# A change to a kernel

A Trainium2 kernel in raw Bass for eight cores. Each change is traced through the code before it is run; then its result is given, and at the end why.

## The inputs

From the reference program:

~~~python
D_MODEL = 1024
BATCH = 16
SEQ = 2048
DEPTH = 1
CHUNK = 64
Q_BLOCK = 128
NORM_EPS = 1e-6
NEG_INF = -1e30
DIFF_HEAD_DIM = 64
DIFF_HEADS = D_MODEL // (2 * DIFF_HEAD_DIM)
DIFF_V_DIM = 2 * DIFF_HEAD_DIM
DIFF_ROT_DIM = DIFF_HEAD_DIM // 4
ROPE_THETA = 500000.0
MLA_HEADS = 8
MLA_NOPE_DIM = 64
MLA_ROPE_DIM = 32
MLA_V_DIM = 64
MLA_Q_LORA = 3 * D_MODEL // 8
MLA_KV_LORA = D_MODEL // 4
MLA_ROPE_THETA = 10000.0
FFN_HIDDEN = ((8 * D_MODEL + 3 * 256 - 1) // (3 * 256)) * 256
PLE_DIM = 256
IN_SPLITS = (
    2 * DIFF_HEADS * DIFF_HEAD_DIM,
    2 * DIFF_HEADS * DIFF_HEAD_DIM,
    DIFF_HEADS * DIFF_V_DIM,
    MLA_Q_LORA,
    MLA_KV_LORA,
    MLA_ROPE_DIM,
    D_MODEL,
    D_MODEL,
)
IN_COLS = sum(IN_SPLITS)
IN_SPLIT_POINTS = [int(c) for c in np.cumsum(IN_SPLITS)[:-1]]
def setup_inputs(seed: int = 0) -> dict:
    key = jax.random.key(seed)
    ks = jax.random.split(key, 32)
    f32 = jnp.float32
    def nrm(k, shape, scale):
        return jax.random.normal(k, shape, f32) * scale
    def gain(k, shape):
        return 1.0 + 0.05 * jax.random.normal(k, shape, f32)
    L, D = DEPTH, D_MODEL
    return {
        "x": nrm(ks[0], (BATCH, SEQ, D), 1.0),
        "p": nrm(ks[1], (DEPTH, BATCH, SEQ, PLE_DIM), 1.0),
        "attn_norm": gain(ks[2], (L, D)),
        "w_in": nrm(ks[3], (L, D, IN_COLS), D ** -0.5),
        "b_gate": nrm(ks[4], (L, 2, D), 0.1),
        "lam_q1": nrm(ks[5], (L, DIFF_HEAD_DIM), 0.1),
        "lam_k1": nrm(ks[6], (L, DIFF_HEAD_DIM), 0.1),
        "lam_q2": nrm(ks[7], (L, DIFF_HEAD_DIM), 0.1),
        "lam_k2": nrm(ks[8], (L, DIFF_HEAD_DIM), 0.1),
        "diff_subln": gain(ks[9], (L, DIFF_V_DIM)),
        "w_o_diff": nrm(ks[10], (L, DIFF_HEADS * DIFF_V_DIM, D), (DIFF_HEADS * DIFF_V_DIM) ** -0.5),
        "q_norm": gain(ks[11], (L, MLA_Q_LORA)),
        "w_uq": nrm(ks[12], (L, MLA_Q_LORA, MLA_HEADS * (MLA_NOPE_DIM + MLA_ROPE_DIM)), MLA_Q_LORA ** -0.5),
        "kv_norm": gain(ks[13], (L, MLA_KV_LORA)),
        "w_ukv": nrm(ks[14], (L, MLA_KV_LORA, MLA_HEADS * (MLA_NOPE_DIM + MLA_V_DIM)), MLA_KV_LORA ** -0.5),
        "w_o_mla": nrm(ks[15], (L, MLA_HEADS * MLA_V_DIM, D), (MLA_HEADS * MLA_V_DIM) ** -0.5),
        "w_out": nrm(ks[16], (L, D, D), D ** -0.5),
        "ffn_norm": gain(ks[17], (L, D)),
        "w_ffn_gate": nrm(ks[18], (L, D, FFN_HIDDEN), D ** -0.5),
        "w_ffn_up": nrm(ks[19], (L, D, FFN_HIDDEN), D ** -0.5),
        "w_ffn_down": nrm(ks[20], (L, FFN_HIDDEN, D), FFN_HIDDEN ** -0.5),
        "ple_norm": gain(ks[21], (L, D)),
        "w_ple_gate": nrm(ks[22], (L, D, D), D ** -0.5),
        "b_ple_gate": nrm(ks[23], (L, D), 0.1),
        "w_ple": nrm(ks[24], (L, PLE_DIM, D), PLE_DIM ** -0.5),
        "final_norm": gain(ks[25], (D,)),
    }
~~~

## The kernel

This version passes the check below. Parts that the changes do not touch are left out, as marked.

~~~python
import math
from contextlib import ExitStack
import numpy as np
import ml_dtypes
import concourse.bass as bass
import concourse.mybir as mybir
from concourse.bass_utils import run_bass_kernel_spmd
F32 = mybir.dt.float32
BF16 = mybir.dt.bfloat16
AF = mybir.ActivationFunctionType
ALU = mybir.AluOpType
AX = mybir.AxisListType
NCORES = 8
SEQ_PER_CORE = 2
SQ = 2048
D = 1024
NT = 16
NB = 4
# ... lines 19 to 29 left out
TRP = 7
# ... lines 31 to 35 left out
        self.filled = [0] * len(SPANS)
        self.at = {}
        self.user = {}
    def begin(self, key, r, counted=True):
        before = sorted({self.user[b] for b in SPANS[r] if b in self.user})
        self.n[r] += 1
        self.filled[r] += counted
        self.at[key] = (r, self.filled[r], self.n[r])
# ... lines 44 to 46 left out
def build_program(nseq=SEQ_PER_CORE):
# ... lines 48 to 82 left out
    with G:
        arena = G.enter_context(nc.sbuf_tensor("arena", [128, 207872 // 2], BF16))
        abase = nc.lookup_mloc(arena).addr
        def at(name, off, shape, dt):
            return nc.alloc_sbuf_tensor_at(name, list(shape), dt, offset=abase + off)
        off = 0
        def const(name, shape, dt):
            nonlocal off
            size = 4 if dt == F32 else 2
            for d in shape[1:]:
                size *= d
            t = at(name, off, shape, dt)
            off += (size + 63) // 64 * 64
            return t
        ident = const("ident_s", [128, 128], BF16)
        ones = const("ones", [128, 128], BF16)
        pdm = const("pdm", [128, 128], BF16)
        pmm = const("pmm", [128, 128], BF16)
        maskl = const("maskl", [128, 128], BF16)
# ... lines 102 to 108 stand in the diff
        stat = const("stat", [128, 64], F32)
        fstat = const("fstat", [128, 64], F32)
        rcs = const("rcs", [128, 16], F32)
        rvt = const("rvt", [128, 16], F32)
        lnv = const("lnv", [128, 16], F32)
        nstat = const("nstat", [128, 64], F32)
        wslot = [const("wslot%d" % i, [128, WS], BF16) for i in range(3)]
        neglam = lsm[:, 5:6]
        R0 = off
        KB = 1024
        x1 = at("x1", R0, [128, NT, D], F32)
        odT = at("odT", R0, [128, 8, SQ], BF16)
        latT = odT
        omT = at("omT", R0 + 32 * KB, [128, 4, SQ], BF16)
        Ct = at("Ct", R0 + 48 * KB, [128, SQ], F32)
        St = at("St", R0 + 56 * KB, [128, SQ], F32)
# ... lines 125 to 135 stand in the diff
            size = 4 if dt == F32 else 2
            for d in shape[1:]:
                size *= d
            t = at(name, z, shape, dt)
            z += (size + 63) // 64 * 64
            return t
        Vbuf = zat("Vbuf", [128, 8704], BF16)
        QT = [zat("QT%d" % i, [128, SQ], BF16) for i in range(2)]
        KT = [zat("KT%d" % i, [128, SQ], BF16) for i in range(2)]
        pt = [zat("pt%d" % i, [128, 1024], BF16) for i in range(6)]
        ubf = [zat("ubf%d" % i, [128, 512], BF16) for i in range(2)]
        rt1 = [zat("rt1%d" % i, [128, 512], F32) for i in range(2)]
# ... lines 148 to 153 left out
        sqs = [[Vbuf[:, (5 * i + j) * 512:(5 * i + j + 1) * 512] for j in range(5)] for i in range(2)]
        lnt = [pt[i][:].bitcast(F32) for i in range(2)]
        rqt = [pt[2 + i][:].bitcast(F32) for i in range(2)]
        Vm = Vbuf[:, 0:16 * 8 * 66].rearrange("p (t h d) -> p t h d", t=16, h=8)
        Vd = Vbuf[:, 0:16 * 4 * 130].rearrange("p (t h d) -> p t h d", t=16, h=4)
        mgT = at("mgT", R0 + 96 * KB, [128, 8, SQ], BF16)
        mc = [[at("mc%d%d" % (k, i), R0 + 128 * KB + 2048 * (4 * i + k), [128, 512], F32) for k in range(4)]
              for i in range(2)]
        xsD = [at("xsD%d" % i, R0 + (64 + 4 * i) * KB, [128, D], F32) for i in range(2)]
        h2T = at("h2T", R0 + 128 * KB, [128, 8, SQ], BF16)
        gbcE = at("gbcE", R0 + 72 * KB, [128, D], F32)
        hnE = [at("hnE%d" % i, R0 + (76 + 2 * i) * KB, [128, D], BF16) for i in range(2)]
        junkE = at("junkE", R0 + 80 * KB, [128, D], BF16)
        hid = at("hid", R0 + 64 * KB, [128, NF, 1024], BF16)
# ... lines 168 to 181 stand in the diff
        junks = {"A": junkA, "E": junkE, "G": junkN}
        NORM = {"A": 0, "E": 1, "G": 2}
        psum = G.enter_context(nc.psum_tensor("ps", [128, 4096], F32))
        ptr_bf = psum[:, 3584:4096].bitcast(BF16)
        accd = psum[:, 2048:3584].rearrange("p (b n) -> p b n", b=3)[:, :, 0:387].rearrange("p b (k d) -> p b k d", k=3)
        def bk(b):
            return psum[:, b * 512:(b + 1) * 512]
# ... lines 189 to 194 left out
        full = [sem("full%d" % i) for i in range(11)]
        back = [sem("back%d" % i) for i in range(11)]
        wfull = [sem("wfull%d" % i) for i in range(3)]
        d_const = sem("d_const")
        d_gbc = sem("d_gbc")
        d_xsA = [sem("d_xsA%d" % i) for i in range(3)]
# ... lines 201 to 203 left out
        d_tab = sem("d_tab")
        d_bbc = sem("d_bbc")
        d_y = [sem("d_y%d" % i) for i in range(2)]
# ... lines 207 to 215 left out
        l_sq = sem("l_sq")
# ... lines 217 to 229 left out
        B = Banks()
# ... lines 231 to 233 left out
        w_last = {}
# ... lines 235 to 286 left out
        GROUPS = (("m", tuple(range(8))), ("d", tuple(range(4))), ("d", tuple(range(4, 8))))
# ... lines 288 to 296 left out
        def order(g):
# ... lines 298 to 300 left out
            rounds, queue, sums, odns, fins = [], [], [], [], []
# ... lines 302 to 312 left out
            while (i + 1) * size < len(st) or av * size < len(st) or queue or sums or odns:
# ... lines 314 to 326 left out
                middle = [("sum", h_, qt) for r, h_, qt in sums if r <= i] + [("odn", h_, qt) for r, h_, qt in odns if r <= i]
                fins += [(i + 1, h_, qt) for r, h_, qt in odns if r <= i]
                odns = [x for x in odns if x[0] > i] + [(i + 1, h_, qt) for r, h_, qt in sums if r <= i]
                sums = [x for x in sums if x[0] > i]
                for k in meets:
                    if st[k][3]:
                        if kind == "m":
                            fins.append((i + 2, st[k][0], st[k][1]))
                        else:
                            sums.append((i + 1, st[k][0], st[k][1]))
                two = [x for _ in range(2 if kind == "m" and len(queue) > 12 else 1) for x in piece(i)]
                rounds.append((first, begun, one, meets, middle, two))
# ... lines 339 to 344 stand in the diff
            def use(key, b, counted=True):
                for r, n in B.begin(key, b, counted):
                    e.wait_ge(back[r], n)
            def wait_w(key):
                slot, count, _ = loads[key]
                e.wait_ge(wfull[slot], count)
            def transposes(key, s, st, t):
                T = (s * 3 + NORM[st]) * NT + t
                use(key, TRP)
                e.wait_ge(n_hn, T + 1)
                src = hns[st][t % 2]
                for c in range(8):
# ... lines 357 to 365 stand in the diff
            def group(out, pairs, done, first=None):
                n = len(pairs)
# ... lines 368 to 376 stand in the diff
                    e.matmul(bk(4)[64:96, :], lhsT=pmm[64:96, 64:96], rhs=ubf[tb % 2][64:96, :], start=True,
                             stop=True).then_inc(full[4], 1)
                    for n, js in enumerate(((0, 1, 2), (3, 4))):
# ... lines 380 to 405 stand in the diff
                wait_w(("mla", s))
                for t in range(NT):
                    b = 4 + t % 3
                    use(("vm", s, t), b)
                    if t == 0:
                        for j in (3, 4):
                            wait_tile(("lat", s, NB - 1, j))
                    group(bk(b), [(latT[:, 3 + c, t * 128:(t + 1) * 128], wv[:, c, :]) for c in range(2)], full[b])
# ... lines 414 to 430 left out
            def finish(s, kind, h, qt):
# ... lines 432 to 436 left out
                if kind == "m":
                    ro = 64 * (h % 2)
                    wait_tile(("acc", s, "m", h, qt))
                    for i in range(4):
                        ins = e.transpose(out=out[ro:ro + 64, i * 128:(i + 1) * 128], in_=omn[n % 2][:, i, :],
                                          identity=ident[:])
                else:
                    e.wait_ge(f_out, n + 1)
                    for i in range(4):
                        ins = e.transpose(out=out[:, i * 128:(i + 1) * 128], in_=odn[n % 2][:, i, :],
                                          identity=ident[:])
                ins.then_inc(full[b], 1)
            def beside(s, kind, what):
# ... lines 450 to 452 left out
                elif what[0] == "mp":
                    _, h, tb = what
                    cs = slice(tb * 512, (tb + 1) * 512)
                    wuq, wkn, _ = w_mla(s)
# ... lines 457 to 465 left out
                elif what[0] == "mr":
                    _, h, tb = what
# ... lines 468 to 470 left out
                    e.matmul(bk(b)[0:96, :], lhsT=pmm[0:96, 0:96], rhs=ubf[nu % 2][0:96, :], start=True,
                             stop=True).then_inc(full[b], 1)
                    nu += 1
                elif what[0] == "dp":
                    _, h, tb, n, part = what
                    cs = slice(tb * 512, (tb + 1) * 512)
# ... lines 477 to 482 left out
                    for c in range(4 * part, 4 * part + 4):
                        ins = e.matmul(bk(b), lhsT=wx[:, c, :], rhs=hT[:, c, cs], start=c == 0, stop=c == 7)
# ... lines 485 to 487 left out
                else:
                    _, h, tb, n = what
# ... lines 490 to 494 left out
            def pe_attn(s, g):
# ... lines 496 to 501 left out
                def score(k):
                    h, qt, _, _, tiles = st[k]
# ... lines 504 to 508 left out
                    for kt, q0, col in tiles:
                        for m in range(1 if kind == "m" else 2):
# ... lines 511 to 513 left out
                            ins = e.matmul(out, lhsT=KT[sl][rows, kt * 128:(kt + 1) * 128],
                                           rhs=QT[sl][rows, qt * 512 + q0:(qt + 1) * 512], start=True, stop=not diag,
                                           skip_group_check=True)
                            if diag and kind == "m":
                                ins = masked(out, rows, 0)
                        if diag and kind == "d":
                            for m in range(2):
                                ins = masked(pair(r)[:, 512 * m + col:512 * m + 512], slice(64 * m, 64 * m + 64), 0)
                    ins.then_inc(full[r], 1)
                def meet(k):
                    h, qt, first, last, tiles = st[k]
# ... lines 525 to 533 left out
                    for kt, q0, col in tiles:
                        for m in range(1 if kind == "m" else 2):
                            for qi in range(q0 // 128, 4):
# ... lines 537 to 541 left out
                                ins = e.matmul(out, lhsT=p[:, c0:c0 + 128], rhs=vv, start=begin, stop=True,
# ... lines 543 to 555 left out
            def pe_c(s):
                k = 0
                for j in range(8):
                    wga, wgb, wod, wom = w_c(s, j)
                    wait_w(("c", s, j))
                    for tb in range(NB):
                        cs = slice(tb * 512, (tb + 1) * 512)
# ... lines 563 to 588 left out
            def pe_f(s):
                k = 0
                for half in range(2):
                    for fb in range(11):
                        wg, wu = w_gu(s, half, fb)
                        wait_w(("gu", s, half, fb))
                        for fc in range(2):
                            for tbh in range(2):
                                tb = 2 * half + tbh
                                cs = slice(tb * 512, (tb + 1) * 512)
# ... lines 599 to 611 left out
                    for nq in range(4):
                        (wd,) = parts(("dn", s, half, nq), (NF, 256))
                        wait_w(("dn", s, half, nq))
                        for tl in range(8):
                            if nq == 0 and tl % 4 == 0:
                                wait_tile(("gu", s, half, 10, 1, tl // 4, 1))
# ... lines 618 to 627 left out
            def p_transposes(s, q):
# ... lines 629 to 631 left out
                for c in range(2):
                    for t in range(4):
                        ins = e.transpose(out=ptr_bf[:, (4 * c + t) * 128:(4 * c + t + 1) * 128],
                                          in_=pb[:, 4 * q + t, c * 128:(c + 1) * 128], identity=ident[:])
                ins.then_inc(full[TRP], 1)
            def pe_g(s):
# ... lines 638 to 640 left out
                for t in range(NT):
                    ts_ = slice(t * 128, (t + 1) * 128)
                    wait_tile(("nG", s, t))
                    for nh in range(2):
# ... lines 645 to 647 left out
                        group(bk(b), [(ones[:], bhl[:, nh * 512:(nh + 1) * 512])] +
                              [(h2g[t % 2][:, c, :], wpg[:, c, :]) for c in range(8)], full[b])
                        b = RING[(k + 1) % 7]
                        k += 2
                        use(("pl", s, t, nh), b)
                        wait_tile(("pt", s, t // 4))
                        group(bk(b), [(pT[:, c, ts_], wpl[:, c, :]) for c in range(2)], full[b])
                    if t + 2 < NT:
                        transposes(("nG", s, t + 2), s, "G", t + 2)
                for nh in range(2):
                    w_last[("pg", s, nh)] = B.at[("pl", s, NT - 1, nh)][:2]
# ... lines 659 to 666 stand in the diff
                    pe_vd(s, g)
                    pe_attn(s, 1 + g)
                pe_c(s)
                pe_d(s)
                pe_f(s)
                pe_g(s)
        def act_prog(e):
            own = 0
            def filled(key):
                b, n, _ = B.at[key]
                e.wait_ge(full[b], n)
                return b
            def gone(key):
                b, _, n = B.at[key]
                e.wait_ge(back[b], n)
            def norm_out(st, s, t, out):
                b = filled(("n" + st, s, t))
                e.activation(out=out, in_=ptr_bf.rearrange("p (c t) -> p c t", c=8), func=AF.Copy).then_inc(back[b], 1)
            def squares(s, st, t):
                T = (s * 3 + NORM[st]) * NT + t
                if T >= 16:
                    e.wait_ge(n_hn, T - 15)
                if T:
                    e.wait_ge(n_sq, T)
# ... lines 691 to 707 stand in the diff
                        e.wait_ge(l_tab, s * NB + tb - 1)
                    for n, nrm in enumerate((384.0, 256.0)):
                        b = filled(("ssq", s, tb, n))
                        e.activation(out=lnt[n], in_=bk(b)[:, 0:512], func=AF.Ln, scale=1.0 / nrm,
                                     bias=EPS).then_inc(back[b], 1)
                    b = filled(("ssv", s, tb))
                    e.activation(out=lnv[:, 4 * tb:4 * tb + 4], in_=bk(b)[:, 0:4], func=AF.Ln, scale=1.0 / 256.0,
                                 bias=EPS).then_inc(back[b], 1)
                    gone(("ssv", s, tb))
                    e.activation(out=rqt[tb % 2], in_=lnt[0], func=AF.Exp, scale=-0.5).then_inc(l_rms, 1)
                    e.activation(out=rkv[:, tb * 512:(tb + 1) * 512], in_=lnt[1], func=AF.Exp, scale=-0.5).then_inc(l_rms, 1)
# ... lines 719 to 730 stand in the diff
                    b = filled(("vm", s, t))
                    e.activation(out=Vm[:, t, :, 0:64], in_=bk(b).rearrange("p (h d) -> p h d", h=8), func=AF.Copy,
                                 scale=rvt[:, t:t + 1]).then_inc(back[b], 1)
            def act_attn(s, g):
                kind, _ = GROUPS[g]
                for k, (h, qt, _, _, tiles) in enumerate(ST[g], step0(s, g)):
                    r = filled(("sc", k))
# ... lines 738 to 745 left out
                    e.activation(out=p, in_=sc, func=AF.Exp, scale=SC_M if kind == "m" else SC_D).then_inc(back[r], 1)
            def act_vd(s, g):
                for t in range(0, NT, 2):
                    b = filled(("vd", s, g, t))
                    e.activation(out=Vd[:, t, :, 0:128], in_=bk(b).rearrange("p (h d) -> p h d", h=4),
                                 func=AF.Copy).then_inc(back[b], 1)
            def act_c(s):
                for j in range(8):
                    for tb in range(NB):
# ... lines 755 to 757 left out
                        for n in range(2):
                            b = filled(("c", s, j, tb, n))
                            e.activation(out=mc[K % 2][n][:], in_=bk(b), func=AF.Sigmoid,
                                         bias=vecs[:, 8 * n + j:8 * n + j + 1]).then_inc(back[b], 1)
            def act_f(s):
                before = []
                for half in range(2):
                    for fb in range(11):
                        for fc in range(2):
                            for tbh in range(2):
# ... lines 768 to 770 left out
                                e.activation(out=sg[len(before) % 3][:], in_=bk(b), func=AF.Silu).then_inc(back[b], 1)
# ... lines 772 to 774 left out
            def final_squares(s, t):
# ... lines 776 to 782 left out
                e.activation(out=junkY[:], in_=x1[:, t, :], func=AF.Square, accum_out=stat[:, c:c + 1]).then_inc(q_sq, 1)
            def act_g(s):
# ... lines 785 to 790 left out
                for t in range(NT):
                    for nh in range(2):
# ... lines 793 to 796 left out
                        e.activation(out=gt[n % 3][:], in_=bk(b), func=AF.Sigmoid).then_inc(back[b], 1)
                    if t:
                        final_squares(s, t - 1)
                    if t + 3 < NT:
                        gone(("dn", s, (t + 3) // 8, 3, (t + 3) % 8))
                        squares(s, "G", t + 3)
                    if t + 2 < NT:
                        norm_out("G", s, t + 2, h2g[t % 2][:])
                final_squares(s, NT - 1)
            e.wait_ge(c_lam, 1)
# ... lines 807 to 821 stand in the diff
            own = 0
            def filled(key):
                b, n, _ = B.at[key]
                e.wait_ge(full[b], n)
                return b
            def gone(key):
                b, _, n = B.at[key]
                e.wait_ge(back[b], n)
            def chain(ins):
                nonlocal own
                own += 1
                ins.then_inc(vs, 1)
                e.wait_ge(vs, own)
            def normed(s, st, t):
                T = (s * 3 + NORM[st]) * NT + t
                c = 4 * (T % 16)
                e.wait_ge(n_rstd, T + 1)
                if t >= 2:
                    filled(("n" + st, s, t - 2))
                e.scalar_tensor_tensor(out=hns[st][t % 2][:], in0=xsA[t % 3][:] if st == "A" else x1[:, t, :],
                                       scalar=nstat[:, c + 2:c + 3], in1=gbc[st][:], op0=ALU.mult,
                                       op1=ALU.mult).then_inc(n_hn, 1)
            def norm_out(st, s, t, dst):
# ... lines 845 to 858 stand in the diff
                    b = filled(("krp", s, tb))
                    gone(("lat", s, tb, 5))
                    for i in range(2):
                        ins = e.tensor_tensor(out=KT[i][rr, cs], in0=bk(b)[rr, :], in1=rt1[tb % 2][rr, :], op=ALU.add)
                    ins.then_inc(back[b], 1)
                    e.wait_ge(l_rms, (s * NB + tb) * 3 + 1)
# ... lines 865 to 885 stand in the diff
                filled(("ssv", s, NB - 1))
                e.wait_ge(l_rms, (s + 1) * NB * 3)
                e.memset(Vm[:, :, :, 64:65], 1.0).then_inc(v_one, 1)
                for t in range(1, NT, 2):
                    b = filled(("vm", s, t))
                    e.tensor_scalar(out=Vm[:, t, :, 0:64], in0=bk(b).rearrange("p (h d) -> p h d", h=8),
                                    scalar1=rvt[:, t:t + 1], scalar2=None, op0=ALU.mult).then_inc(back[b], 1)
            nu = 0
            def finish(s, kind, h, qt):
                b = filled(("fin", s, kind, h, qt))
                src = bk(b).bitcast(BF16)
                qs = slice(qt * 512, (qt + 1) * 512)
                if kind == "m":
                    ro = 64 * (h % 2)
                    e.tensor_copy(out=omT[ro:ro + 64, h // 2, qs], in_=src[ro:ro + 64, 0:512]).then_inc(back[b], 1)
                else:
                    e.tensor_scalar(out=odT[:, h, qs], in0=src[:, 0:512], scalar1=vecs[:, 21:22], scalar2=None,
                                    op0=ALU.mult).then_inc(back[b], 1)
            def beside(s, kind, what):
# ... lines 905 to 907 left out
                elif what[0] == "mp":
                    _, h, tb = what
                    cs = slice(tb * 512, (tb + 1) * 512)
                    b = filled(("kn", s, h, tb))
                    e.tensor_tensor(out=KT[h % 2][0:64, cs], in0=bk(b)[0:64, :], in1=rkv[0:64, cs],
                                    op=ALU.mult).then_inc(back[b], 1)
                    b = filled(("uq", s, h, tb))
                    e.tensor_tensor(out=ubf[nu % 2][0:96, :], in0=bk(b)[0:96, :], in1=St[0:96, cs], op=ALU.mult)
                    e.tensor_tensor(out=rt1[nu % 2][0:96, :], in0=bk(b)[0:96, :], in1=Ct[0:96, cs],
                                    op=ALU.mult).then_inc(back[b], 1)
                elif what[0] == "mr":
                    _, h, tb = what
                    cs = slice(tb * 512, (tb + 1) * 512)
                    b = filled(("mr", s, h, tb))
                    gone(("uq", s, h, tb))
                    e.tensor_tensor(out=QT[h % 2][0:96, cs], in0=bk(b)[0:96, :], in1=rt1[nu % 2][0:96, :],
                                    op=ALU.add).then_inc(back[b], 1)
                    nu += 1
                elif what[0] == "dp":
                    _, h, tb, n, part = what
                    if part:
                        cs = slice(tb * 512, (tb + 1) * 512)
                        b = filled(("dp", s, h, tb, n))
                        if (h, tb, n) == (0, 0, 0):
                            e.wait_ge(d_tab, (4 * s + 4) * 16)
                        e.tensor_tensor(out=ubf[nu % 2][:], in0=bk(b), in1=St[:, cs], op=ALU.mult)
                        e.tensor_tensor(out=rt1[nu % 2][:], in0=bk(b), in1=Ct[:, cs], op=ALU.mult).then_inc(back[b], 1)
                else:
                    _, h, tb, n = what
                    cs = slice(tb * 512, (tb + 1) * 512)
                    b = filled(("dr", s, h, tb, n))
                    gone(("dp", s, h, tb, n))
                    e.tensor_tensor(out=(KT, QT)[n][h % 2][:, cs], in0=bk(b), in1=rt1[nu % 2][:],
                                    op=ALU.add).then_inc(back[b], 1)
                    nu += 1
            def dve_attn(s, g):
# ... lines 944 to 946 left out
                def block(k):
                    h, qt, _, _, _ = st[k]
                    n = s * 32 + h * 4 + qt
                    e.wait_ge(a_av, k0 + k + 1)
                    if kind == "m":
# ... lines 952 to 956 left out
                        e.tensor_tensor(out=omn[n % 2][:], in0=accm(a)[:, :, 0:64],
                                        in1=rc.unsqueeze(2).broadcast_to([128, 4, 64]),
                                        op=ALU.mult).then_inc(back[a], 1)
# ... lines 960 to 1020 left out
            def dve_d(s):
                for t in range(NT + 1):
# ... lines 1023 to 1029 left out
                    if t:
                        if t == 1:
                            e.wait_ge(d_gbc, 16 * (3 * s + 2))
# ... lines 1033 to 1036 left out
            def dve_f(s):
                k = 0
                for half in range(2):
                    for fb in range(11):
                        for fc in range(2):
                            for tbh in range(2):
                                gone(("gu", s, half, fb, fc, tbh, 0))
                                b = filled(("gu", s, half, fb, fc, tbh, 1))
                                e.tensor_tensor(out=hid[:, 2 * fb + fc, tbh * 512:(tbh + 1) * 512], in0=bk(b),
                                                in1=sg[k % 3][:], op=ALU.mult).then_inc(back[b], 1)
# ... lines 1047 to 1049 left out
                    for nq in range(4):
                        for tl in range(8):
                            t = half * 8 + tl
                            b = filled(("dn", s, half, nq, tl))
                            e.tensor_tensor(out=x1[:, t, nq * 256:(nq + 1) * 256], in0=bk(b)[:, 0:256],
                                            in1=x1[:, t, nq * 256:(nq + 1) * 256], op=ALU.add).then_inc(back[b], 1)
                            if half and nq < 2 and tl % 4 == 3:
                                q = 2 * nq + tl // 4
                                b = filled(("pt", s, q))
                                e.tensor_copy(out=pT[:, :, q * 512:(q + 1) * 512],
                                              in_=ptr_bf.rearrange("p (c t) -> p c t", c=2)).then_inc(back[b], 1)
                            if half and nq == 3 and tl < 3:
                                if tl == 0:
                                    e.wait_ge(d_gbc, 16 * (3 * s + 3))
                                normed(s, "G", tl)
            def result(s, t):
# ... lines 1066 to 1068 left out
                if T >= 2:
                    e.wait_ge(d_y[T % 2], 16 * (T // 2))
                e.scalar_tensor_tensor(out=ys[T % 2][:], in0=x1[:, t, :], scalar=stat[:, c + 2:c + 3], in1=gfb[:],
                                       op0=ALU.mult, op1=ALU.mult).then_inc(q_y, 1)
            def dve_g(s):
                e.wait_ge(d_bbc, 16 * (s + 1))
                for t in range(NT):
                    for nh in range(2):
# ... lines 1077 to 1080 left out
                        e.tensor_tensor(out=gt[n % 3][:], in0=bk(b), in1=gt[n % 3][:], op=ALU.mult).then_inc(back[b], 1)
# ... lines 1082 to 1095 left out
            chain(e.tensor_copy(out=bhi[32:33, :], in_=brow[32:33, :]))
            e.tensor_tensor(out=bhl[32:33, :], in0=brow[32:33, :], in1=bhi[32:33, :], op=ALU.subtract).then_inc(c_dve, 1)
            e.wait_ge(d_const, 160)
            e.tensor_tensor(out=lprod[:, 0, :], in0=lamt[:, 0, :], in1=lamt[:, 1, :], op=ALU.mult)
            chain(e.tensor_tensor(out=lprod[:, 1, :], in0=lamt[:, 2, :], in1=lamt[:, 3, :], op=ALU.mult))
            e.tensor_reduce(out=lsm[:, 0:2], in_=lprod[:], axis=AX.X, op=ALU.add).then_inc(c_lam, 1)
            e.wait_ge(as_, 1)
# ... lines 1103 to 1110 stand in the diff
                    dve_vd(s, g)
                    dve_attn(s, 1 + g)
                dve_c(s)
                dve_d(s)
                dve_f(s)
                dve_g(s)
        def pool_prog(e):
            own = 0
            def block_rstd(s, h):
                nonlocal own
                for n in range(s * 32 + h * 4, s * 32 + h * 4 + 4):
                    c = 4 * (n % 4)
                    e.wait_ge(f_var, n + 1)
                    e.tensor_scalar(out=fstat[:, 16 + c:20 + c], in0=fstat[:, c:c + 4], scalar1=1.0 / 128, scalar2=EPS,
                                    op0=ALU.mult, op1=ALU.add).then_inc(ps, 1)
# ... lines 1126 to 1142 left out
            def load(key, *pairs):
                slot, _, before = loads[key]
                if before is not None:
                    b, n = w_last[before]
                    e.wait_ge(full[b], n)
# ... lines 1148 to 1155 left out
            for s in range(nseq):
                wl, wkr = w_lat(s)
# ... lines 1158 to 1188 left out
                b, n, _ = B.at[("d", s, NT - 1, 1)]
                e.wait_ge(full[b], n)
# ... lines 1191 to 1210 left out
        def sp_prog(e):
            def gone(key):
                b, _, n = B.at[key]
                e.wait_ge(back[b], n)
            def filled(key):
                b, n, _ = B.at[key]
                e.wait_ge(full[b], n)
# ... lines 1218 to 1223 left out
            def x_tile(s, t):
                if t >= 3:
                    e.wait_ge(n_hn, s * 48 + t - 2)
                e.dma_start(out=xsA[t % 3][:], in_=x_d[s, t * 128:(t + 1) * 128, :]).then_inc(d_xsA[t % 3], 16)
            def tables(k):
                for i, tab in enumerate((Ct, St)):
                    e.dma_start(out=tab[:], in_=tab_d[2 * k + i]).then_inc(d_tab, 16)
            for s in range(nseq):
                if s == 0:
# ... lines 1233 to 1239 stand in the diff
                e.dma_start(out=gbcE[:], in_=g_ffn_d.partition_broadcast(128)).then_inc(d_gbc, 16)
                for t in range(NT):
# ... lines 1242 to 1248 stand in the diff
                    filled(("dn", s, 1, 3, 7))
                    e.dma_start(out=gbcA[:], in_=g_attn_d.partition_broadcast(128)).then_inc(d_gbc, 16)
                    for t in range(3):
                        x_tile(s + 1, t)
                for t in range(NT):
                    T = s * NT + t
                    e.wait_ge(q_y, T + 1)
                    e.dma_start(out=y_d[s, t * 128:(t + 1) * 128, :], in_=ys[T % 2][:]).then_inc(d_y[T % 2], 16)
                if s + 1 < nseq:
                    tables(0)
                    for t in range(3, NT):
                        x_tile(s + 1, t)
            for i in range(2):
                e.wait_ge(d_y[i], 16 * 8 * nseq)
        with nc.Block() as block:
            @block.tensor
            def _(e):
                pe_prog(e)
            @block.scalar
            def _(e):
                act_prog(e)
            @block.vector
            def _(e):
                dve_prog(e)
            @block.gpsimd
            def _(e):
                pool_prog(e)
            @block.sync
            def _(e):
# ... lines 1278 to 1319 left out
def kernel(x, p, attn_norm, w_in, b_gate, lam_q1, lam_k1, lam_q2, lam_k2, diff_subln, w_o_diff, q_norm, w_uq,
# ... lines 1321 to 1325 left out
    B = x.shape[0]
    nseq = B // NCORES
    w_ukv_ = f(w_ukv)[0].reshape(256, 8, 2, 64)
    vecs = np.zeros((128, 24), np.float32)
# ... lines 1330 to 1358 left out
~~~

## The check

Each version is built for the chip and then run in the instruction-level simulator with its race detector on. The run must end, and the outputs must be finite and agree with the reference within bounds. A version can fail by a data race, a semaphore race, a deadlock, NaN or inf, wrong values, a read of memory that it has not written, or a refusal by the build. The simulator fills memory that was never written with NaN and refuses most reads of bytes that still belong to an earlier tile.

## Change 1, to the kernel above

~~~diff
--- before.py
+++ after.py
@@ -102,7 +102,6 @@
         maskr = const("maskr", [128, 64], BF16)
         vecs = const("vecs_s", [128, 24], F32)
         lamt = const("lamt", [128, 4, 64], F32)
-        lprod = const("lprod", [128, 2, 64], F32)
         lsm = const("lsm", [128, 8], F32)
         mhalf = const("mhalf", [128, 1], F32)
         bhl = const("bhl", [128, D], BF16)
@@ -125,11 +124,13 @@
         hT = at("hT", R0 + 64 * KB, [128, 8, SQ], BF16)
         Z = R0 + 96 * KB
         brow = at("brow", R0, [128, D], F32)
+        lprod = at("lprod", R0 + 8 * KB, [128, 2, 64], F32)
         bhi = at("bhi", R0 + 4 * KB, [128, D], BF16)
-        xsA = [at("xsA%d" % i, R0 + (96 + 4 * i) * KB, [128, D], F32) for i in range(3)]
-        gbcA = at("gbcA", R0 + 116 * KB, [128, D], F32)
-        hnA = [at("hnA%d" % i, R0 + (120 + 2 * i) * KB, [128, D], BF16) for i in range(2)]
-        junkA = at("junkA", R0 + 126 * KB, [128, D], BF16)
+        xsA = [at("xsA%d" % i, R0 + (106 + 4 * i) * KB, [128, D], F32) for i in range(3)]
+        gbcA = at("gbcA", R0 + 137 * KB, [128, D], F32)
+        hnA = [at("hnA%d" % i, R0 + (157 + 2 * i) * KB, [128, D], BF16) for i in range(2)]
+        junkA = at("junkA", R0 + 118 * KB, [128, D], BF16)
+        assert R0 + 161 * KB <= 207872
         z = Z
         def zat(name, shape, dt):
             nonlocal z
@@ -168,14 +169,14 @@
         sg = [at("sg%d" % i, R0 + (108 + 2 * i) * KB, [128, 512], F32) for i in range(3)]
         pb = at("pb", R0 + 114 * KB, [128, NT, 256], BF16)
         pT = at("pT", R0 + 128 * KB, [128, 2, SQ], BF16)
-        gbcG = at("gbcG", R0 + 136 * KB, [128, D], F32)
-        gfb = at("gfb", R0 + 140 * KB, [128, D], F32)
+        gbcG = at("gbcG", R0 + 118 * KB, [128, D], F32)
+        gfb = at("gfb", R0 + 122 * KB, [128, D], F32)
         hnG = [at("hnG%d" % i, R0 + (144 + 2 * i) * KB, [128, D], BF16) for i in range(2)]
         gt = [at("gt%d" % i, R0 + (148 + 2 * i) * KB, [128, 512], F32) for i in range(3)]
         junkN = at("junkN", R0 + 154 * KB, [128, D], BF16)
-        junkY = at("junkY", R0 + 124 * KB, [128, D], BF16)
+        junkY = at("junkY", R0 + 141 * KB, [128, D], BF16)
         h2g = [at("h2g%d" % i, R0 + (156 + 2 * i) * KB, [128, 8, 128], BF16) for i in range(2)]
-        ys = [at("ys%d" % i, R0 + (108 + 4 * i) * KB, [128, D], F32) for i in range(2)]
+        ys = [at("ys%d" % i, R0 + (96 + 4 * i) * KB, [128, D], F32) for i in range(2)]
         assert R0 + 160 * KB <= 207872
         gbc = {"A": gbcA, "E": gbcE, "G": gbcG}
         hns = {"A": hnA, "E": hnE, "G": hnG}
@@ -339,6 +340,8 @@
                 i += 1
             return rounds, [x[1:] for x in fins]
         ORDER = [order(g) for g in range(3)]
+        LAT = (5, 0, 1, 2, 3, 4)
+        LAT_AT = ((0, 1), (2,), (3, 4), (5,))
         def xs_count(s, t):
             return 16 * (s * (6, 5, 5)[t % 3] + t // 3 + 1)
         def pe_prog(e):
@@ -357,9 +360,6 @@
                     i = e.transpose(out=ptr_bf[:, c * 128:(c + 1) * 128], in_=src[:, c * 128:(c + 1) * 128],
                                     identity=ident[:])
                 i.then_inc(full[TRP], 1)
-            def pe_norm(s, st):
-                for t in range(NT):
-                    transposes(("n" + st, s, t), s, st, t)
             def wait_tile(key):
                 b, _, n = B.at[key]
                 e.wait_ge(back[b], n)
@@ -368,9 +368,8 @@
                 for i, (lh, rh) in enumerate(pairs):
                     ins = e.matmul(out, lhsT=lh, rhs=rh, start=i == 0, stop=i == n - 1)
                 ins.then_inc(done, 1)
-            def pe_latents(s):
+            def pe_norm_latents(s):
                 wl, wkr = w_lat(s)
-                wait_w(("lat", s))
                 def sums(tb):
                     use(("krp", s, tb), 4)
                     wait_tile(("lat", s, tb, 5))
@@ -380,26 +379,35 @@
                         e.wait_ge(l_sq, (s * NB + tb) * 5 + js[-1] + 1)
                         use(("ssq", s, tb, n), 5 + n)
                         group(bk(5 + n), [(ones[:], sqs[tb % 2][j]) for j in js], full[5 + n])
-                    use(("ssv", s, tb), TRP)
+                    use(("ssv", s, tb), 3)
                     for t in range(4):
                         for j in (3, 4):
-                            ins = e.matmul(bk(TRP)[:, t:t + 1], lhsT=sqs[tb % 2][j][:, t * 128:(t + 1) * 128],
+                            ins = e.matmul(bk(3)[:, t:t + 1], lhsT=sqs[tb % 2][j][:, t * 128:(t + 1) * 128],
                                            rhs=ones[:, 0:1], start=j == 3, stop=j == 4, skip_group_check=True)
-                    ins.then_inc(full[TRP], 1)
-                for tb in range(NB):
+                    ins.then_inc(full[3], 1)
+                def latent(tb, n):
                     cs = slice(tb * 512, (tb + 1) * 512)
-                    for t in range(4 * tb, 4 * tb + 4):
-                        wait_tile(("nA", s, t))
-                    for n, j in enumerate((5, 0, 1, 2, 3, 4)):
-                        b = (6 * tb + n) % 4
-                        use(("lat", s, tb, j), b)
-                        if j < 5:
-                            group(bk(b), [(wl[:, c, j * 128:(j + 1) * 128], hT[:, c, cs]) for c in range(8)], full[b])
-                        else:
-                            group(bk(b)[64:96, :], [(wkr[:, c, :], hT[:, c, cs]) for c in range(8)], full[b])
-                        if n == 1 and tb:
-                            sums(tb - 1)
-                    w_last[("lat", s)] = B.at[("lat", s, tb, 4)][:2]
+                    j = LAT[n]
+                    if n == 0:
+                        if tb == 0:
+                            wait_w(("lat", s))
+                        for t in (4 * tb + 2, 4 * tb + 3):
+                            wait_tile(("nA", s, t))
+                    b = n % 3
+                    use(("lat", s, tb, j), b)
+                    if j < 5:
+                        group(bk(b), [(wl[:, c, j * 128:(j + 1) * 128], hT[:, c, cs]) for c in range(8)], full[b])
+                    else:
+                        group(bk(b)[64:96, :], [(wkr[:, c, :], hT[:, c, cs]) for c in range(8)], full[b])
+                    w_last[("lat", s)] = B.at[("lat", s, tb, j)][:2]
+                for t in range(NT + 4):
+                    if t < NT:
+                        transposes(("nA", s, t), s, "A", t)
+                    tb = t // 4 - 1
+                    if tb > 0 and t % 4 == 1:
+                        sums(tb - 1)
+                    for n in LAT_AT[t % 4] if tb >= 0 else ():
+                        latent(tb, n)
                 sums(NB - 1)
             def pe_vm(s):
                 _, _, wv = w_mla(s)
@@ -659,8 +667,7 @@
             e.wait_ge(d_const, 160)
             e.wait_ge(c_dve, 4)
             for s in range(nseq):
-                pe_norm(s, "A")
-                pe_latents(s)
+                pe_norm_latents(s)
                 pe_vm(s)
                 pe_attn(s, 0)
                 for g in range(2):
@@ -691,17 +698,13 @@
                 c = 4 * (T % 16)
                 e.activation(out=junks[st][:], in_=xsA[t % 3][:] if st == "A" else x1[:, t, :], func=AF.Square,
                              accum_out=nstat[:, c:c + 1]).then_inc(n_sq, 1)
-            def act_norm(s, st, dst, lag, last):
-                for t in range(NT + lag):
-                    if t < NT:
-                        if st == "A":
-                            e.wait_ge(d_xsA[t % 3], xs_count(s, t))
-                        else:
-                            gone(("d", s, t, 1))
-                        squares(s, st, t)
-                    if t >= lag and (t - lag) % 2 == 0 and t - lag < last:
-                        norm_out(st, s, t - lag, dst[:, :, (t - lag) * 128:(t - lag + 1) * 128])
-            def act_latents(s):
+            def act_norm_e(s):
+                for t in range(NT):
+                    gone(("d", s, t, 1))
+                    squares(s, "E", t)
+                    if t >= 2 and t % 2 == 0:
+                        norm_out("E", s, t - 2, h2T[:, :, (t - 2) * 128:(t - 1) * 128])
+            def act_norm_latents(s):
                 def norms(tb):
                     n0 = (s * NB + tb) * 3
                     if n0 >= 6:
@@ -719,12 +722,22 @@
                     e.activation(out=rvt[:, 4 * tb:4 * tb + 4], in_=lnv[:, 4 * tb:4 * tb + 4], func=AF.Exp,
                                  scale=-0.5).then_inc(l_rms, 1)
                     e.wait_ge(l_rms, n0 + 3)
-                for tb in range(NB):
-                    for j in range(5):
-                        b = filled(("lat", s, tb, j))
-                        e.activation(out=sqs[tb % 2][j], in_=bk(b), func=AF.Square).then_inc(l_sq, 1)
-                        if j == 0 and tb:
-                            norms(tb - 1)
+                if s:
+                    for i in range(2):
+                        e.wait_ge(d_y[i], 16 * 8 * s)
+                for t in range(NT + 4):
+                    if t < NT:
+                        e.wait_ge(d_xsA[t % 3], xs_count(s, t))
+                        squares(s, "A", t)
+                    if t % 2 and t < NT:
+                        norm_out("A", s, t - 1, hT[:, :, (t - 1) * 128:t * 128])
+                    tb = t // 4 - 1
+                    if tb > 0 and t % 4 == 1:
+                        norms(tb - 1)
+                    for j in [LAT[n] for n in LAT_AT[t % 4] if tb >= 0]:
+                        if j < 5:
+                            b = filled(("lat", s, tb, j))
+                            e.activation(out=sqs[tb % 2][j], in_=bk(b), func=AF.Square).then_inc(l_sq, 1)
                 norms(NB - 1)
             def act_vm(s):
                 for t in range(0, NT, 2):
@@ -807,15 +820,14 @@
             e.activation(out=lsm[:, 2:4], in_=lsm[:, 0:2], func=AF.Exp).then_inc(as_, 1)
             own += 1
             for s in range(nseq):
-                act_norm(s, "A", hT, 1, NT)
-                act_latents(s)
+                act_norm_latents(s)
                 act_vm(s)
                 act_attn(s, 0)
                 for g in range(2):
                     act_vd(s, g)
                     act_attn(s, 1 + g)
                 act_c(s)
-                act_norm(s, "E", h2T, 2, NT - 2)
+                act_norm_e(s)
                 act_f(s)
                 act_g(s)
         def dve_prog(e):
@@ -845,14 +857,7 @@
                 b = filled(("n" + st, s, t))
                 e.tensor_copy(out=dst[:, :, t * 128:(t + 1) * 128],
                               in_=ptr_bf.rearrange("p (c t) -> p c t", c=8)).then_inc(back[b], 1)
-            def dve_norm_a(s):
-                e.wait_ge(d_gbc, 16 * (3 * s + 1))
-                for t in range(NT + 1):
-                    if t < NT:
-                        normed(s, "A", t)
-                    if t and t % 2 == 0:
-                        norm_out("A", s, t - 1, hT)
-            def dve_latents(s):
+            def dve_norm_latents(s):
                 rr = slice(64, 96)
                 def norms(tb):
                     cs = slice(tb * 512, (tb + 1) * 512)
@@ -865,21 +870,29 @@
                     e.tensor_tensor(out=Ct[0:96, cs], in0=Ct[0:96, cs], in1=rqt[tb % 2][0:96, :], op=ALU.mult)
                     e.tensor_tensor(out=St[0:96, cs], in0=St[0:96, cs], in1=rqt[tb % 2][0:96, :],
                                     op=ALU.mult).then_inc(l_tab, 1)
-                for tb in range(NB):
+                e.wait_ge(d_gbc, 16 * (3 * s + 1))
+                for t in range(NT + 4):
+                    if t < NT:
+                        normed(s, "A", t)
+                    if t and t % 2 == 0 and t <= NT:
+                        norm_out("A", s, t - 1, hT)
+                    tb = t // 4 - 1
                     cs = slice(tb * 512, (tb + 1) * 512)
-                    b = filled(("lat", s, tb, 5))
-                    if tb == 0:
-                        e.wait_ge(d_tab, (4 * s + 2) * 16)
-                    e.tensor_tensor(out=ubf[tb % 2][rr, :], in0=bk(b)[rr, :], in1=St[rr, cs], op=ALU.mult)
-                    e.tensor_tensor(out=rt1[tb % 2][rr, :], in0=bk(b)[rr, :], in1=Ct[rr, cs],
-                                    op=ALU.mult).then_inc(back[b], 1)
-                    for j in range(5):
-                        e.wait_ge(l_sq, (s * NB + tb) * 5 + j + 1)
-                        b, _, _ = B.at[("lat", s, tb, j)]
-                        e.tensor_scalar(out=latT[:, j, cs], in0=bk(b), scalar1=vecs[:, 16 + j:17 + j], scalar2=None,
-                                        op0=ALU.mult).then_inc(back[b], 1)
-                        if j == 0 and tb:
-                            norms(tb - 1)
+                    if tb > 0 and t % 4 == 1:
+                        norms(tb - 1)
+                    for j in [LAT[n] for n in LAT_AT[t % 4] if tb >= 0]:
+                        if j == 5:
+                            b = filled(("lat", s, tb, 5))
+                            if tb == 0:
+                                e.wait_ge(d_tab, (4 * s + 2) * 16)
+                            e.tensor_tensor(out=ubf[tb % 2][rr, :], in0=bk(b)[rr, :], in1=St[rr, cs], op=ALU.mult)
+                            e.tensor_tensor(out=rt1[tb % 2][rr, :], in0=bk(b)[rr, :], in1=Ct[rr, cs],
+                                            op=ALU.mult).then_inc(back[b], 1)
+                        else:
+                            e.wait_ge(l_sq, (s * NB + tb) * 5 + j + 1)
+                            b, _, _ = B.at[("lat", s, tb, j)]
+                            e.tensor_scalar(out=latT[:, j, cs], in0=bk(b), scalar1=vecs[:, 16 + j:17 + j], scalar2=None,
+                                            op0=ALU.mult).then_inc(back[b], 1)
                 norms(NB - 1)
                 e.wait_ge(l_tab, (s + 1) * NB)
             def dve_vm(s):
@@ -1103,8 +1116,7 @@
             chain(e.tensor_tensor(out=lsm[:, 4:5], in0=lsm[:, 3:4], in1=lsm[:, 2:3], op=ALU.subtract))
             chain(e.tensor_scalar(out=lsm[:, 5:6], in0=lsm[:, 4:5], scalar1=-LAM_INIT, scalar2=None, op0=ALU.add))
             for s in range(nseq):
-                dve_norm_a(s)
-                dve_latents(s)
+                dve_norm_latents(s)
                 dve_vm(s)
                 dve_attn(s, 0)
                 for g in range(2):
@@ -1233,7 +1245,8 @@
                     e.dma_start(out=gbcA[:], in_=g_attn_d.partition_broadcast(128)).then_inc(d_gbc, 16)
                     for t in range(NT):
                         x_tile(s, t)
-                    tables(0)
+                        if t == 3:
+                            tables(0)
                 gone(("mr", s, 7, 3))
                 tables(1)
                 e.wait_ge(c_mg, 32 * (s + 1))
@@ -1242,7 +1255,7 @@
                     if t >= 2:
                         gone(("d", s, t - 2, 1))
                     e.dma_start(out=xsD[t % 2][:], in_=x_d[s, t * 128:(t + 1) * 128, :]).then_inc(d_xsD[t % 2], 16)
-                filled(("gu", s, 1, 10, 1, 1, 1))
+                filled(("pt", s, 3))
                 e.dma_start(out=gbcG[:], in_=g_ple_d.partition_broadcast(128)).then_inc(d_gbc, 16)
                 e.dma_start(out=gfb[:], in_=g_fin_d.partition_broadcast(128)).then_inc(d_bbc, 16)
                 if s + 1 < nseq:
~~~

### Trace

1. The hunks in order.
- Constants: `lprod` leaves the constant area and moves to R0+8K.
- A-phase buffers, in KB from R0: `xsA` 106–118, `junkA` 118–120, `gbcA` 137–141, `hnA` 157–161, plus a new assert.
- G-phase buffers: `gbcG` 118–122, `gfb` 122–126, `junkY` 141–143, `ys` 96–104.
- `LAT`, `LAT_AT` are added and `pe_norm` is removed.
- PE: the norm and latent loops merge, latent banks become 0–2, and `ssv` goes from bank 7 to bank 3.
- ACT: `act_norm_e` and the merged `act_norm_latents`, with a new wait on `d_y`.
- DVE: merged `dve_norm_latents`.
- SP: `tables(0)` is issued after x tile 3; `gbcG`/`gfb` loads wait on `("pt", s, 3)`.

2. Space. Constants without the weight slots: five bf16 128-wide tiles 1280, `maskr` 128, `vecs` 128, `lamt` 1024, `lsm` 64, `mhalf` 64, `bhl` 2048, `stat` and `fstat` 512, `rcs`, `rvt`, `lnv` 192, `nstat` 256. The sum is 5696 bytes. The new assert needs R0 ≤ 207872 − 164864 = 43008, so the three slots may take 37312 bytes, or `WS` ≤ 6218. The printed "dn" weight needs 22·256 = 5632 elements. `WS` itself is left out, so the margin cannot be fixed. A `WS` of 5632 or 6144 fits; at 6144 the old `lprod` would have overshot by 64 bytes.

3. Does `lprod` clash at R0+8K? `brow` ends at 4K and `bhi` at 6K; `latT[:, 2]` covers 8–12K. DVE writes and reduces `lprod`, then waits `as_`, which ACT raises only after `c_lam` from the reduce. `latT` is written afterwards by the same DVE program. Closed.

4. Do the A buffers overlap anything live beside them? Z starts at 96: `Vbuf` 96–113, `QT` 113–121, `KT` 121–129, `pt` 129–141, `ubf` 141–143, `rt1` 143–147.
`sqs` takes 10 KB of `Vbuf`, 96–106; `xsA` begins at 106. `lnt` is 129–133 and `rqt` 133–137; `gbcA` begins at 137. KT rows 64–96, written in DVE `norms`, lie above `junkA`.
`rkv` stands in left-out lines 148–153; whether it ends by 157, below `hnA`, cannot be formed. An 8 KB `rkv` directly after `rt1` would end at 155.

5. Later overwrites in one sequence. ACT and DVE write `Vm` (to 112.5) over `xsA`. PE "vm" waits on the last latents, whose DVE back increments follow every `normed` read. ACT's own squares precede. QT writes over `junkA` follow ACT squares through `n_sq`, the rstd and DVE. `Vm` over `sqs`: ACT has waited `filled(("ssv", s, 3))`, and DVE waits it too. Closed.

6. Phase G against the next sequence. `x_tile(s+1, 0..2)` fills 106–118 after `filled(("dn", s, 1, 3, 7))`. There `hid` ends at 108 and its last PE reads are those matmuls; `sg` 108–114 was consumed before `hid` was complete; `pb` 114–122 was transposed earlier. `gbcA` at 137–141 lies between `pT` (ends 136) and `junkY` (141).
`hnA` overlaps `h2g` 156–160: DVE reaches `normed(s+1, "A", 0)` only after consuming PE's last "pl" output, and PE's `h2g` reads come before it.

7. Can ACT's `junkA` (118–120) destroy `gbcG`, or `sqs` (96–106) overwrite `ys` before its DMA read? `if s:` waits both `d_y[i]` to `16 * 8 * s`, which is 128 for s = 1: eight stores of 16 on each semaphore. The Trainium skill states that the full 16 is needed for a DMA to have landed, and the total is the full count of all stores so far. No later store can add to it, since the next `ys` depends on this ACT program. Stored y implies every `gbcG` and `gfb` read is done. DVE follows ACT through `n_rstd`. Closed.

8. `gbcG` at 118–122 lies over `pb` tiles 8–15. SP waits `filled(("pt", s, 3))`, PE's last p transpose. PE matmuls complete in program order, as the Trainium skill says on the tensor engine, so transposes 0–2 are done too. `gfb` at 122–126 lies over `mgT`, whose PE reads belong to the earlier `pe_d`. DVE needs `gbcG` at nq 3, while its pt copies end at nq 1, so SP's wait is met earlier. No cycle.

9. `ys` at 96–104 overlies `hid`. DVE writes it in `dve_g`, after consuming all "dn" outputs. `junkY` at 141–143 meets `ubf` in the next sequence; DVE's `result` needs ACT's final squares first. Closed.

10. Deadlock in the merged loop, by hand. t = 0–3: PE transposes; ACT takes even tiles at odd t, DVE odd tiles at even t.
t = 4: DVE `normed(4)` waits nA 2, then copies nA 3. PE transposes tile 4 after back of nA 3, then latent 5 in bank 0 and latent 0 in bank 1. DVE frees bank 0, waits `l_sq` ≥ 1; ACT squares tile 4 and then latent 0. ACT needs x tile 4, which needs `n_hn` ≥ 2. Met.
t = 5: ACT copies nA 4; latent 1 in bank 2. t = 6: DVE copies nA 5; latents 2, 3 in banks 0, 1, already freed. t = 7: latent 4 in bank 2.
t = 9: PE transposes 9, which needs ACT's `norm_out` of 8 and DVE's `normed(9)`, both before their `norms(0)`. Then `sums(0)` has `l_sq` = 5 from t = 7, and both `norms(0)` go on. t = 13 repeats it.

11. Last trips. t = 16: DVE copies nA 15 since `t <= NT`; PE latent(3, 0) waits nA 14, 15. t = 17: `sums(2)`/`norms(2)`, with ACT's table wait met by DVE `norms(0)`. t = 19: latent 4, then `sums(3)`/`norms(3)`. All six latents per block appear on PE and DVE, and latents 0 to 4 on ACT, in the same order. Each back semaphore's increments are serialised by PE's `use`.

12. Double buffers. `sqs[0]` is rewritten at t = 12, after ACT waited ssq and ssv of block 0 at t = 9. `ubf[0]` is rewritten at t = 12, after DVE's `filled` of krp 0 at t = 9. In bank 3 each ssv column runs its start and stop pair before the next column starts, so clearing written bits loses no open sum.

13. Does every hT column exist before a latent reads it? Latent n = 0 waits tiles 4tb+2 and 4tb+3; the earlier two were waited by `use(key, TRP)` in the transposes. `w_last` ends on latent 4 of block 3, the last use of `wl`. In Pool the rstd lines are left out; the loop opens on `w_lat`.

14. SP: `x_tile(0, 3)` needs `n_hn` ≥ 1, then tables; DVE first needs the tables at t = 4. `act_norm_e` emits even tiles 0–12, as lag 2 with last 14 did.

15. Forecast: every traced access is ordered. The riskiest is `sqs`/`junkA` over the previous sequence's `ys`/`gbcG`, closed by the `d_y` wait. What remains open is the unseen size of `WS` and the end of the left-out Z buffers. A pass is expected.

Verdict before the run: it passes the check (chance of passing: 85 in 100).

### Result

The version passed the check. It also gave the right result on a Trainium2 chip.

## Why change 1 passed

A near version deadlocked:

~~~text
DeadlockException: Deadlock detected!
simulate(): machine quiescent with 5 timeline(s) still parked — deadlock:
  Core 0: ACT waits for PE, PE waits for ACT.
  Core 0: ACT is stuck at I-26614 (EventSemaphore, just before kernel.py:717): full7 (Sem107) is 10 and must be >= 11. PE I-330 (Matmult, kernel.py:385) would add 1, but comes 8 instructions after I-322, where PE is stuck; 533 more instructions would add to it.
  Core 0: PE is stuck at I-322 (EventSemaphore, just before kernel.py:385): back7 (Sem118) is 9 and must be >= 10. ACT I-26615 (Activation, kernel.py:717) would add 1, but comes 1 instruction after I-26614, where ACT is stuck; 534 more instructions would add to it.
[cut]
~~~

From that version to this one:

~~~diff
--- before.py
+++ after.py
@@ -380,10 +380,10 @@
                         use(("ssq", s, tb, n), 5 + n)
                         group(bk(5 + n), [(ones[:], sqs[tb % 2][j]) for j in js], full[5 + n])
-                    use(("ssv", s, tb), TRP)
+                    use(("ssv", s, tb), 3)
                     for t in range(4):
                         for j in (3, 4):
-                            ins = e.matmul(bk(TRP)[:, t:t + 1], lhsT=sqs[tb % 2][j][:, t * 128:(t + 1) * 128],
+                            ins = e.matmul(bk(3)[:, t:t + 1], lhsT=sqs[tb % 2][j][:, t * 128:(t + 1) * 128],
                                            rhs=ones[:, 0:1], start=j == 3, stop=j == 4, skip_group_check=True)
-                    ins.then_inc(full[TRP], 1)
+                    ins.then_inc(full[3], 1)
                 def latent(tb, n):
                     cs = slice(tb * 512, (tb + 1) * 512)
@@ -394,5 +394,5 @@
                         for t in (4 * tb + 2, 4 * tb + 3):
                             wait_tile(("nA", s, t))
-                    b = (6 * tb + n) % 4
+                    b = n % 3
                     use(("lat", s, tb, j), b)
                     if j < 5:
~~~

The easiest place to break was the bank of `ssv`. At t = 9 PE issues `transposes(("nA", s, 9), ...)` into `TRP`, and only then `sums(0)`. ACT at t = 9 runs `norm_out` for tile 8, then `norms(0)`, which waits `filled(("ssv", s, 0))`. Tile 9, an odd tile, is copied out by DVE only at its t = 10, after DVE's own `norms(0)` at t = 9, which needs ACT's `l_rms`.

With `ssv` in `TRP`, `use` makes PE wait until transpose 9 is evacuated, while its evacuation waits on `l_rms`, which ACT raises only after `ssv`. That is the ring of the near version. Its message fits: back7 is 9 and must be 10 for PE's `ssv` matmul, while ACT waits for full7 to be 11, one more than ten transposes (tiles 0 to 9). The printed part of the message names only ACT and PE; DVE's part is read from the code.

`use(("ssv", s, tb), 3)` with `bk(3)` and `full[3]` removes the shared bank, and `b = n % 3` keeps latents out of bank 3. PE can then run `ssv` with transpose 9 still in bank 7. The deciding rule, one bank holding one unconsumed fill, comes from the code's `use`.

The trace in hindsight. The forecast was right. Step 10 decided it: its t = 9 trip reaches `sums(0)` and finds both `norms(0)` go on, but it lists only the `l_sq` count and never says that transpose 9 is still unevacuated in `TRP` then, nor that bank 3 is why this does no harm. Step 12 treats bank 3 only for accumulation. Step 5's wait on `filled(("ssv", s, 3))` does order `Vm` over every `sqs` read, since PE's `ssv` comes last. Step 2 is false in "`WS` ≤ 6218": `const` rounds each slot up to 64 bytes, so a slot may take at most 12416 bytes and `WS` may be at most 6208; this does not touch the verdict. Steps 2 and 4 rested on left-out `WS` and the end of `rkv`; the build and run settle that nothing there fails.

To carry over. When two stages are merged into one interleaved loop, list for each PSUM bank which fill is still unconsumed when the next use of that bank is issued, and follow its consumer's own waits on the other engines.
